# A change to a kernel

A Trainium2 kernel in raw Bass. Each change is traced through the code before it is run; then its result is given, and at the end why.

## The inputs

From the reference program:

~~~python
D_MODEL = 1024
BATCH = 1
SEQ = 2048
DEPTH = 1
DEC_BATCH = 1
DEC_SEQ = 256
PAST_LEN = 128
D_MIX = D_MODEL
D_HYENA = D_MIX // 2
HYENA_GROUPS = 8
HYENA_ORDER = 2
SHORT_CONV = 3
FILTER_BANDS = 16
FILTER_EMB = 1 + 2 * FILTER_BANDS
FILTER_HIDDEN = 64
N_DIR = 2
DECAY_MIN = -math.log(1e-2) / 1.5
DECAY_MAX = -math.log(1e-2) / 0.3
DECAY_SHIFT = 0.05
N_HEADS = 8
QK_NOPE = 64
QK_ROPE = 32
QK_HEAD = QK_NOPE + QK_ROPE
V_HEAD = 64
D_ATTN = N_HEADS * V_HEAD
Q_LORA = 256
KV_LORA = 128
ROPE_THETA = 10000.0
Q_BLOCK = 128
N_EXPERTS = 16
EC_CAPACITY = 2
D_EXPERT = 512
EPS = 1e-6
COL_HYENA = (HYENA_ORDER + 1) * D_HYENA
COL_Q = COL_HYENA + Q_LORA
COL_KV = COL_Q + KV_LORA
D_IN = COL_KV + QK_ROPE
kernel_name = "hymba_hyena_mla_ec_encoder"
~~~

The reference program's inputs, by name, type and shape:

~~~text
x_prompt: float32 [1, 2048, 1024]
x_sample: float32 [1, 256, 1024]
attn_norm: float32 [1, 1024]
w_in: float32 [1, 1024, 1952]
conv_w: float32 [1, 3, 1536]
conv_b: float32 [1, 1536]
filt_w1: float32 [1, 33, 64]
filt_b1: float32 [1, 64]
filt_w2: float32 [1, 64, 64]
filt_b2: float32 [1, 64]
filt_w3: float32 [1, 64, 2048]
filt_freq: float32 [1, 64]
filt_decay: float32 [1, 2, 2, 512]
hyena_bias: float32 [1, 2, 512]
q_a_norm: float32 [1, 256]
w_uq: float32 [1, 256, 768]
kv_a_norm: float32 [1, 128]
w_ukv: float32 [1, 128, 1024]
q_norm: float32 [1, 96]
k_norm: float32 [1, 96]
out_norm: float32 [1, 1024]
w_out: float32 [1, 1024, 1024]
mlp_norm: float32 [1, 1024]
w_router: float32 [1, 1024, 16]
w_gate: float32 [1, 16, 1024, 512]
w_up: float32 [1, 16, 1024, 512]
w_down: float32 [1, 16, 512, 1024]
~~~

## The kernel

This version passes the check below. Parts that the changes do not touch are left out, as marked.

~~~python
import math
from contextlib import ExitStack
import numpy as np
import concourse.bass as bass
from concourse import mybir
F32, F16, BF16 = mybir.dt.float32, mybir.dt.float16, mybir.dt.bfloat16
I32, U32 = mybir.dt.int32, mybir.dt.uint32
ALU = mybir.AluOpType
ACT = mybir.ActivationFunctionType
AX = mybir.AxisListType
P = 128
D = 1024
KD = D // P
GROUPS = (2048, 256)
T = sum(GROUPS)
NT = T // P
NTP = GROUPS[0] // P
DH = 512
CH = 3 * DH
QL, KVL, RD = 256, 128, 32
CM = QL + KVL + RD
NH, ND, QH, VH = 8, 64, 96, 64
E_N, FE = 16, 512
FEAT, FH = 33, 64
N2 = 64
EPS = 1e-6
CAPS = tuple(2 * n // E_N for n in GROUPS)
LG_GROUPS = 4
ROUNDS = 15
LG_ROWS = P // LG_GROUPS
LG_COLUMNS = (GROUPS[0] + 2 * GROUPS[1]) // LG_GROUPS
# ... lines 32 to 43 left out
    last = np.zeros((2, J // 2, N1, J, T1))
# ... lines 45 to 91 left out
    half = w * np.exp(-1j * np.pi * b / N1)
# ... lines 93 to 96 left out
        for at, sign in ((0, 1), (2, -1)):
            for m in range(2):
                out[at + m, j, 0, :, j], out[at + m, j, 1, :, j] = slots(w), slots(sign * other)
    for at, part in ((0, np.real), (2, np.imag)):
# ... lines 101 to 171 left out
TAKEN = []
def semaphores(nc, ctx, prefix):
    def sem(name):
        TAKEN.append(nc.alloc_semaphore(prefix + name))
        return TAKEN[-1]
# ... lines 177 to 188 left out
def copy_rows(eng, tile, ap, i, sem, store=False):
# ... lines 190 to 199 left out
def project(nc, io):
    W = T // 2
# ... lines 202 to 212 left out
    with ExitStack() as ctx:
        def sb(name, shape, dt=F32):
            return ctx.enter_context(nc.sbuf_tensor("pj_" + name, shape, dt))
        sem = semaphores(nc, ctx, "pj_")
        xT, xL = sb("xT", [P, KD, T], F16), sb("xL", [P, KD, T], F16)
# ... lines 218 to 227 left out
        eye = sb("eye", [P, P])
# ... lines 229 to 253 left out
        feats, arg, turns, h1, h2 = (view(R1, n * W, [2 * FEAT if n == 0 else P, W]) for n in range(5))
# ... lines 255 to 261 left out
        junk = squares[:, D + NH * VH:D + NH * VH + QL]
# ... lines 263 to 274 left out
        hT = [view(R2, 6656 + b * H2 * P, [QH, H2, P]) for b in range(2)]
        ps = ctx.enter_context(nc.psum_tensor("pj_ps", [P, 8, 512], F32))
# ... lines 277 to 279 left out
        pU = [ps[:, b, :] for b in range(2)]
# ... lines 281 to 284 left out
        pN = ps[:, 7, 3 * P:3 * P + 1]
# ... lines 286 to 297 left out
        x_turned, x_first, x_second = sem("x_turned"), sem("x_first"), sem("x_second")
# ... lines 299 to 318 left out
        def part_of(w, i):
            return w[:, i * KP:(i + 1) * KP, :]
        @block.sync
        def _(sp):
            copy_rows(sp, x[0], x_rows(0), 0, x_in[0])
            sp.dma_start(gainx, io["attn_norm"].to_broadcast([P, D])).then_inc(gain_in, 16)
            sp.dma_start(eye[:, :], io["tab_eye"]).then_inc(gain_in, 16)
# ... lines 326 to 445 left out
        def _(act):
# ... lines 447 to 451 left out
            def copy_xT(t):
                act.wait_ge(x_turned, t + 1)
                if t == 0:
                    act.wait_ge(x_sized, 3)
                for k in (slice(0, KD // 2), slice(KD // 2, KD)):
                    act.activation(xT[:, k, rows(t)], pX[t % 2][:, k, :], ACT.Copy, scale=x_scale[:, 0:1]).then_inc(x_first, 1)
            def copy_c(t):
# ... lines 459 to 461 left out
                act.activation(c[:, t, :], pC, ACT.Copy, scale=w_back["c"][:, 0:1]).then_inc(c_moved, 1)
# ... lines 463 to 473 left out
            def move_size(g):
                act.wait_ge(w_summed[g], 1)
                act.activation(w_each[g][:, :], pW[g], ACT.Copy, accum_out=w_size[g][:, 0:1]).then_inc(w_sized[g], 1)
# ... lines 477 to 482 left out
            def split_chunk(n):
# ... lines 484 to 487 left out
                act.activation(wH[n % 2][:, :, :], wch[:, :, :], ACT.Copy, scale=w_scale["u"][:, 0:1]).then_inc(wH_made, 1)
# ... lines 489 to 502 left out
            for i in range(C_PARTS):
                act.activation(part_of(wcH, i), part_of(wc, i), ACT.Copy, scale=w_scale["c"][:, 0:1]).then_inc(cH_made, 1)
# ... lines 505 to 549 left out
            def copy_cT(m):
# ... lines 551 to 553 left out
                act.activation(cT[m % 2][:, :, :], pT.rearrange("p (k t) -> p k t", k=3), ACT.Copy).then_inc(cT_ready, 1)
# ... lines 555 to 560 left out
            def move_k(m):
# ... lines 562 to 566 left out
                act.activation(v[m % 2], pK[:, :, ND:], ACT.Copy).then_inc(k_moved, 1)
# ... lines 568 to 574 left out
            def put(m, half):
                if half == 0 and m >= 2:
                    act.wait_ge(out_done[m % 2], 32 * (m // 2))
                for n in (2 * half, 2 * half + 1):
                    act.wait_ge(heads_turned, 4 * m + n + 1)
                    act.activation(hT[m % 2][:, 4 * n:4 * n + 4, :], pH[n % 2][0:QH, :, :], ACT.Copy).then_inc(hT_ready, 1)
                if half:
                    act.wait_ge(hT_ready, 4 * m + 4)
                    act.dma_start(io["QK"][:, :, rows(m)].rearrange("h d t -> d h t"), hT[m % 2]).then_inc(out_done[m % 2], 16)
# ... lines 584 to 621 left out
        def _(pe):
            def turn_x(t):
# ... lines 624 to 628 left out
                last.then_inc(x_turned, 1)
# ... lines 630 to 640 left out
            def add_squares(g, n):
                pe.wait_ge(w_squared[g], n)
                pe.matmul(pW[g], ones[:, :], w_sum[g][:, :], start=True, stop=True).then_inc(w_summed[g], 1)
# ... lines 644 to 656 left out
            for t in range(NT):
# ... lines 658 to 664 left out
                if t == 6:
                    pe.wait_ge(v_squared, 1)
                    pe.matmul(pN, ones[:, :], v_sq[:, :], start=True, stop=True).then_inc(v_summed, 1)
# ... lines 668 to 737 left out
        def _(dve):
            dve.memset(w1, 0.0).then_inc(cleared, 1)
            dve.memset(w2, 0.0).then_inc(cleared, 1)
            def norm(t):
# ... lines 742 to 744 left out
                if t >= 2:
                    dve.wait_ge(x_turned, t - 1)
# ... lines 747 to 752 left out
            def angles(n):
# ... lines 754 to 761 left out
                dve.tensor_scalar(turns, arg, 1 / (2 * math.pi), ROUND, ALU.mult, ALU.add).then_inc(f_chain, 1)
                dve.wait_ge(f_chain, at + 1)
                dve.tensor_scalar(turns, turns, ROUND, None, ALU.subtract).then_inc(f_chain, 1)
            def fold(n):
                at = F_STEPS * n + len(FCH) + 2
                for m, part in enumerate(TWO_PI):
                    dve.wait_ge(f_chain, at + m)
                    dve.scalar_tensor_tensor(arg, turns, -part, arg, ALU.mult, ALU.add).then_inc(f_chain, 1)
# ... lines 770 to 790 left out
            def bound_values():
                dve.wait_ge(v_summed, 1)
                dve.tensor_scalar(v_size[:, :], pN, KVL / V_MOST ** 2, 1e-30, ALU.mult, ALU.add).then_inc(v_sized, 1)
# ... lines 794 to 866 left out
            def add_squares(m):
                dve.wait_ge(heads_sq, m + 1)
                if m:
                    dve.wait_ge(with_eps2, 2 * m)
                for g in range(2):
                    heads = slice(NH * g, NH * g + NH)
                    dve.tensor_reduce(ss[:, heads], sq[:, heads, :], AX.X, ALU.add).then_inc(summed, 1)
            def norm_heads(m):
                xh = qk[m % 2]
                turn = xh[:, :, ND:]
# ... lines 877 to 888 left out
                dve.tensor_tensor(ra, turn, cos, ALU.mult).then_inc(chain, 1)
                dve.tensor_tensor(rb[:, :, 0:half], turn[:, :, half:], nsin, ALU.mult).then_inc(chain, 1)
                dve.tensor_tensor(rb[:, :, half:], turn[:, :, 0:half], sin, ALU.mult).then_inc(chain, 1)
                dve.wait_ge(chain, 7 * m + 7)
                dve.tensor_tensor(turn, ra, rb, ALU.add).then_inc(roped, 1)
# ... lines 894 to 924 left out
        at = (2 * d + order) * DH
        sp.dma_start(ahead["w3"][d * FH:(d + 1) * FH, :], io["filt_w3"][0, :, at:at + DH]).then_inc(landed, 16)
        sp.dma_start(ahead["decay"][:, d, :], io["filt_decay"][0, d, order:order + 1, :].to_broadcast([P, DH])).then_inc(landed, 16)
    for g, at in enumerate((0, NTP)):
# ... lines 929 to 937 left out
def attend(nc, io, z, ahead):
    L, LS = GROUPS
# ... lines 940 to 945 left out
    CW = 512
    NC = L // CW
# ... lines 948 to 970 left out
    with ExitStack() as ctx:
# ... lines 972 to 975 left out
        sem = semaphores(nc, ctx, "at_")
        eye = sb("eye", [P, P])
# ... lines 978 to 1044 left out
        def _(sp):
# ... lines 1046 to 1073 left out
            sp.dma_start(eye[:, :], io["tab_eye"]).then_inc(consts, 16)
# ... lines 1075 to 1157 left out
        def _(pe):
# ... lines 1159 to 1161 left out
            def slot(h, b, qb, j):
                if j == 0:
                    pe.wait_ge(split, SPLITS * h + pieces_until(("k", 0, qb if short(h) else NC - 1), ("q", 0, qb)))
# ... lines 1165 to 1177 left out
            def lead(h, b, qb, at):
                for j in slots_of(h, at):
                    slot(h, b, qb, j)
                if at == last_in(h):
                    pe.wait_ge(max_ready, NQ * h + qb + 1)
                    pe.transpose(pM[0][0:TQ, 0:P], mx[:, :], eye[:, :]).then_inc(max_turned, 1)
# ... lines 1184 to 1242 left out
        def _(dve):
# ... lines 1244 to 1257 left out
            def slot(h, qb, j):
# ... lines 1259 to 1266 left out
                dve.tensor_reduce(mxs[:, j // NC, j % NC:j % NC + 1], pM[j % 2][:, :], AX.X, ALU.max).then_inc(pM_free, 1)
# ... lines 1268 to 1375 left out
def first_stage(nc, io, s, order):
# ... lines 1377 to 1380 left out
    with ExitStack() as ctx:
# ... lines 1382 to 1385 left out
        sem = semaphores(nc, ctx, f"fs{order}_")
# ... lines 1387 to 1396 left out
        if closes:
            gin, zb, biased_y = sb("gin", [P, GB, 2, DH]), sb("zb", [P, DH]), sb("biased_y", [P, DH])
            pY = ps("pY")
# ... lines 1400 to 1475 left out
        def _(act):
# ... lines 1477 to 1490 left out
            def lag(i):
                b = i % 2
                if closes:
# ... lines 1494 to 1496 left out
                    act.activation(a[:, b, 0, :], pZ[:, 0, :], ACT.Copy).then_inc(z_moved, 1)
                if i >= 2:
                    act.wait_ge(a_out[b], 16 * (i // 2))
                for m in range(2):
                    act.wait_ge(a_made, 2 * i + m + 1)
                    act.activation(a[:, b, 2 + m, :], pA[m][:, i % AB, :], ACT.Copy).then_inc(a_moved, 1)
# ... lines 1503 to 1577 left out
        def _(dve):
# ... lines 1579 to 1584 left out
            def step(i):
# ... lines 1586 to 1593 left out
                if closes:
# ... lines 1595 to 1598 left out
                    dve.tensor_tensor(biased_y[:, :], pY[:, i % 2, :], zb[:, :], ALU.add).then_inc(closed, 1)
# ... lines 1600 to 1640 left out
def spectrum_products(nc, io, s, order):
# ... lines 1642 to 1648 left out
    with ExitStack() as ctx:
# ... lines 1650 to 1653 left out
        sem = semaphores(nc, ctx, f"sp{order}_")
# ... lines 1655 to 1661 left out
        xs = sb("xs", [P, 2, DH])
# ... lines 1663 to 1725 left out
        def _(act):
# ... lines 1727 to 1736 left out
            def move_x(n):
# ... lines 1738 to 1740 left out
                act.activation(xs[:, n % 2, :], pX[n % 2][:, :], ACT.Copy, scale=TAB_SCALE ** -2).then_inc(x_moved, 1)
            act.wait_ge(summed, 1)
            act.activation(each[:, 0:NT], pSum[:, 0:NT], ACT.Copy, accum_out=total[:, 0:1]).then_inc(totalled, 1)
            act.activation(each[:, NT:], pSum[:, NT:], ACT.Copy, accum_out=total[:, 1:2]).then_inc(totalled, 1)
# ... lines 1745 to 1841 left out
def merge(nc, io, s):
# ... lines 1843 to 1846 left out
    with ExitStack() as ctx:
# ... lines 1848 to 1851 left out
        sem = semaphores(nc, ctx, "mg_")
# ... lines 1853 to 1866 left out
        eye = sb("eye", [P, P])
# ... lines 1868 to 1871 left out
        junk = sb("junk", [P, D], BF16)
# ... lines 1873 to 1880 left out
        xT = s["hidden"][:, LG_COLUMNS:LG_COLUMNS + D].rearrange("p (k t) -> p k t", k=KD)
        pY, pX = ps("pY", [P, KD, P]), ps("pX", [P, KD, P])
        pU, pL, pV = ps("pU", [P, D]), ps("pL", [P, LG_ROWS]), ps("pV", [P, DH])
        eye_in, mgain_in, wr_cleared, wr_in = sem("eye_in"), sem("mgain_in"), sem("wr_cleared"), sem("wr_in")
# ... lines 1885 to 1896 left out
        x_turned, xT_ready, routed, lg_ready = sem("x_turned"), sem("xT_ready"), sem("routed"), sem("lg_ready")
# ... lines 1898 to 1911 left out
        def _(sp):
# ... lines 1913 to 1921 left out
            sp.dma_start(eye[:, :], io["tab_eye"]).then_inc(eye_in, 16)
# ... lines 1923 to 2009 left out
        def _(act):
# ... lines 2011 to 2029 left out
            def copy_xT(t):
                act.wait_ge(x_turned, t + 1)
                if t:
                    act.wait_ge(routed, t)
                for h in range(2):
                    act.activation(xT[:, 4 * h:4 * h + 4, :], pX[:, 4 * h:4 * h + 4, :], ACT.Copy).then_inc(xT_ready, 1)
            def copy_logits(t):
# ... lines 2037 to 2045 left out
                act.activation(to, of, ACT.Copy, scale=x_back[:, 0:1]).then_inc(lg_ready, 1)
            def high_x(t):
# ... lines 2048 to 2050 left out
                act.activation(parts[t % 2][:, 0, :], xn[:, t % 2, :], ACT.Copy).then_inc(x_high, 1)
# ... lines 2052 to 2055 left out
            def square_x(t):
# ... lines 2057 to 2065 left out
                act.activation(junk[:, :], x2[:, b, :], ACT.Square, scale=D ** -0.5, accum_out=mx[:, b:b + 1]).then_inc(x_squared, 1)
            def high_w(i):
# ... lines 2068 to 2070 left out
                act.activation(wH[i], places[i], ACT.Copy, scale=scaled_gain[:, i // 2:i // 2 + 1]).then_inc(wH_made, 1)
            act.wait_ge(w_summed, 1)
            act.activation(w_each[:, :], pW, ACT.Copy, scale=MOST ** -2, accum_out=w_size[:, 0:1]).then_inc(w_sized, 1)
# ... lines 2074 to 2108 left out
        def _(pe):
# ... lines 2110 to 2124 left out
            def turn_x(t):
# ... lines 2126 to 2132 left out
                last.then_inc(x_turned, 1)
# ... lines 2134 to 2161 left out
            pe.wait_ge(eye_in, 16)
# ... lines 2163 to 2179 left out
        def _(dve):
# ... lines 2181 to 2199 left out
            def add(t):
# ... lines 2201 to 2205 left out
                for h in range(2):
                    dve.scalar_tensor_tensor(x2[:, b, h * 512:(h + 1) * 512], pU[:, h * 512:(h + 1) * 512], w_back[:, 0:1],
                                             x[:, b, h * 512:(h + 1) * 512], ALU.mult, ALU.add).then_inc(added, 1)
            def norm_x(t):
                b = t % 2
                dve.wait_ge(root_x, t + 1)
                if t >= 2:
                    dve.wait_ge(x_turned, t - 1)
# ... lines 2214 to 2221 left out
            def leave_y(t):
                for h in range(2):
                    k = slice(4 * h, 4 * h + 4)
                    dve.wait_ge(yT_ready, 2 * t + h + 1)
                    dve.scalar_tensor_tensor(yL[t % 2][:, k, :], pY[:, k, :], Y_SCALE, yT[t % 2][:, k, :],
# ... lines 2227 to 2257 left out
SLOT_TILES = ((0, 0, P), (0, P, P), (1, 0, CAPS[1]))
NTOK = sum(n for _, _, n in SLOT_TILES)
PARTS = P // CAPS[1]
DOWN_ORDER = (0, 2, 1)
W_PARTS = 4
D_PARTS = 2
def moe(nc, io):
    with ExitStack() as ctx:
        def sb(name, dt=F32):
            return ctx.enter_context(nc.sbuf_tensor("mo_" + name, [P, len(SLOT_TILES), E_N], dt))
        chosen = {"gather": sb("gather", I32), "scatter": sb("scatter", I32)}
        sem = semaphores(nc, ctx, "mo_")
        weights = {"raw": ctx.enter_context(nc.sbuf_tensor("mo_raw", [P, 2, KD, FE], F32)),
                   "sums": ctx.enter_context(nc.sbuf_tensor("mo_sums", [P, W_PARTS], F32)),
                   "ones": ctx.enter_context(nc.sbuf_tensor("mo_ones", [P, P], F32)),
                   "tiny": ctx.enter_context(nc.sbuf_tensor("mo_tiny", [P, 2], F32)),
                   "size": ctx.enter_context(nc.sbuf_tensor("mo_size", [P, 4 + W_PARTS], F32)),
                   "x_scale": ctx.enter_context(nc.sbuf_tensor("mo_x_scale", [P, 1], F32))}
        for name, shape, dt in (("hi", [P, 2, KD, FE], F16), ("lo", [P, 2, KD, FE], F16), ("scale", [P, 1], F32)):
            weights[name] = [ctx.enter_context(nc.sbuf_tensor(f"mo_{name}{b}", shape, dt)) for b in range(2)]
        weights["down"] = ctx.enter_context(nc.sbuf_tensor("mo_down", [P, FE // P, D], F32))
        weights["down_in"] = [sem(f"down_in{i}") for i in range(D_PARTS)]
        weights["raw_in"] = [sem(f"raw_in{i}") for i in range(W_PARTS)]
# ... lines 2281 to 2284 left out
def load_gate_up(eng, io, weights, e, i):
    rows = slice(i % 2 * D // 2, (i % 2 + 1) * D // 2)
    in_ = io[("w_gate", "w_up")[i // 2]][0, e, rows, :]
    eng.dma_start(part_of(weights["raw"], i), in_.rearrange("(k p) f -> p k f", p=P)).then_inc(weights["raw_in"][i], 16)
def part_of(w, i):
    g, half = divmod(i, 2)
    return w[:, g, half * KD // 2:(half + 1) * KD // 2, :]
def square_part(act, weights, e, i, junk):
    act.wait_ge(weights["raw_in"][i], 16 * e + 16)
    if i == 0 and not (isinstance(e, int) and e == 0):
        act.wait_ge(weights["summed"], e)
    act.activation(junk, part_of(weights["raw"], i), ACT.Square, scale=1 / MOST,
                   accum_out=weights["sums"][:, i:i + 1]).then_inc(weights["squared"], 1)
def add_squares(pe, weights, out, e):
    pe.wait_ge(weights["squared"], W_PARTS * e + W_PARTS)
    if not (isinstance(e, int) and e == 0):
        pe.wait_ge(weights["sized"], e)
    pe.matmul(out, weights["ones"][:, :], weights["sums"][:, :], start=True, stop=True).then_inc(weights["summed"], 1)
def move_size(act, weights, total, e):
    act.wait_ge(weights["summed"], e + 1)
    if not (isinstance(e, int) and e == 0):
        act.wait_ge(weights["floored"], e)
    act.activation(weights["size"][:, 4:], total, ACT.Copy, accum_out=weights["size"][:, 0:1]).then_inc(weights["sized"], 1)
def find_scale(pool, weights, e, b):
    size, tiny = weights["size"], weights["tiny"]
    pool.wait_ge(weights["sized"], e + 1)
    if not (isinstance(e, int) and e == 0):
        pool.wait_ge(weights["powered"], e)
    pool.tensor_tensor(size[:, 1:2], size[:, 0:1], tiny[:, 0:1], ALU.add).then_inc(weights["floored"], 1)
    pool.wait_ge(weights["floored"], e + 1)
    if not early(e):
        pool.wait_ge(weights["lo_made"], W_PARTS * (e - 1))
    pool.tensor_tensor(weights["scale"][b][:, :], size[:, 1:2], tiny[:, 1:2], ALU.pow).then_inc(weights["powered"], 1)
def make_hi(act, weights, e, b, i):
    if i == 0:
        act.wait_ge(weights["powered"], e + 1)
        act.wait_ge(weights["squared"], W_PARTS * e + W_PARTS)
    act.activation(part_of(weights["hi"][b], i), part_of(weights["raw"], i), ACT.Copy, scale=weights["scale"][b][:, 0:1]
                   ).then_inc(weights["hi_made"], 1)
def make_lo(eng, weights, e, b, i):
    eng.wait_ge(weights["hi_made"], W_PARTS * e + i + 1)
    eng.scalar_tensor_tensor(part_of(weights["lo"][b], i), part_of(weights["raw"], i), weights["scale"][b][:, 0:1],
                             part_of(weights["hi"][b], i), ALU.mult, ALU.subtract).then_inc(weights["lo_made"], 1)
# ... lines 2328 to 2333 left out
def choose(nc, io, chosen, weights):
    NC, NJ = len(SLOT_TILES), NTP // 4 + 1
# ... lines 2336 to 2339 left out
    assert LG_GROUPS == 4 and GROUPS == (NP * P, NS * H) and CAPS == (2 * P, P // PARTS) and E_N == 16
    with ExitStack() as ctx:
# ... lines 2342 to 2345 left out
        sem = semaphores(nc, ctx, "ch_")
        eye = sb("eye", [P, P])
# ... lines 2348 to 2353 left out
        upto, sooner = (order[:, :].bitcast(F16)[:, n * P:(n + 1) * P] for n in range(2))
        same16 = sb("same16", [P, 8], F16)
        ones, eights = sb("ones", [P, P], F16), sb("eights", [P, P], F16)
        keep = [sb(f"keep{b}", [P, 2, 4, E_N], I32) for b in range(2)]
        cand = sb("cand", [P, 2, 3, E_N], I32)
        mask, mask_s = sb("mask", [P, NP, 3, E_N], F16), sb("mask_s", [P, NS, 3, E_N], F16)
        over, tied = sb("over", [P, NP + NS, E_N], F16), sb("tied", [P, NP + NS, E_N], F16)
        allowed, taken = sb("allowed", [P, NP + NS, E_N], F16), sb("taken", [P, NP + NS, E_N], F16)
        nothing = sb("nothing", [P, 2, E_N], F16)
        over_sum, tied_sum, taken_sum = sb("over_sum", [P, 2, E_N], F16), sb("tied_sum", [P, 4, E_N], F16), sb("taken_sum", [P, 4, E_N], F16)
        slot, slot_a, slot_b = (sb(n, [P, NP + NS, E_N], I32) for n in ("slot", "slot_a", "slot_b"))
        at_a, at_b = (sb(n, [P, NP + NS, E_N], F16) for n in ("at_a", "at_b"))
        in_a, in_b = (sb(n, [P, NP + NS, 2, 16, 8], F16) for n in ("in_a", "in_b"))
        own, listed = sb("own", [P, 2, 2, 16, 8]), sb("listed", [P, 2, 2, 16])
        spread = sb("spread", [P, NC, 2, 8, 16], F16)
        token = sb("token", [P, NC, E_N])
        pT = ps("pT", [P, 8, 4, LG_ROWS])[:, 8 - NJ:, :, :]
        logits = pT[:, :, :, 0:E_N]
        pN = ps("pN", [P, 512])
        pC = ps("pC", [P, 512])[:, 0:2 * 3 * E_N].rearrange("p (g j e) -> p g j e", g=2, j=3)
        pP = ps("pP", [P, 512])
        before, before_s = pP[:, 0:NP * E_N].rearrange("p (t e) -> p t e", e=E_N), pP[0:H, NP * E_N:(NP + NS) * E_N].rearrange("p (t e) -> p t e", e=E_N)
        pO = [ps(f"pO{g}", [P, 512])[:, 0:2 * P].rearrange("p (s b e) -> p s b e", s=2, b=16) for g in range(2)]
        pF = ps("pF", [P, 512])[:, 0:NC * E_N].rearrange("p (c e) -> p c e", c=NC)
# ... lines 2378 to 2388 left out
        def _(sp):
            sp.dma_start(eye[:, :], io["tab_eye"]).then_inc(loaded, 16)
# ... lines 2391 to 2395 left out
            for i in range(W_PARTS):
# ... lines 2397 to 2405 left out
            for i in range(W_PARTS):
# ... lines 2407 to 2411 left out
        def _(pool):
            pool.memset(ones[:, :], 1.0).then_inc(ones_made, 1)
            pool.memset(eights[:, :], float(CAPS[0] // CAPS[1])).then_inc(ones_made, 1)
            pool.memset(slot[:, :, :], 0).then_inc(ones_made, 1)
            pool.memset(nothing[:, :, :], 0.0).then_inc(ones_made, 1)
            pool.memset(weights["ones"][:, :], 1.0).then_inc(consts, 1)
            pool.wait_ge(consts, 1)
            pool.memset(weights["tiny"][:, 0:1], 1e-30).then_inc(consts, 1)
            pool.wait_ge(consts, 2)
# ... lines 2421 to 2427 stand in the diff
            pe.transpose(pT[:, 0, :, :].rearrange("p q e -> p (q e)"), lg[:, GROUPS[0] // LG_GROUPS:], eye[:, :])
            for n in range(4):
                last = pe.transpose(pT[:, 1:NJ, n, :], lg[:, n * P:(n + 1) * P], eye[:, :])
            last.then_inc(turned, 1)
# ... lines 2432 to 2464 left out
            for n in range(ROUNDS):
                count(n)
                if n == ROUNDS // 4:
                    add_squares(pe, weights, pN[:, 0:W_PARTS], 0)
# ... lines 2469 to 2480 left out
            last.then_inc(spotted, 1)
            pe.wait_ge(spread_made, 1)
            for c in range(NC):
                for g in range(2):
# ... lines 2485 to 2491 stand in the diff
            act.activation(ex[:, :, :, :], ex[:, :, :, :], ACT.Exp).then_inc(exps, 1)
            for i in range(W_PARTS):
                square_part(act, weights, 0, i, part_of(weights["hi"][0], i))
            move_size(act, weights, pN[:, 0:W_PARTS], 0)
            for i in range(W_PARTS):
                make_hi(act, weights, 0, 0, i)
            square_part(act, weights, 1, 0, part_of(weights["hi"][1], 0))
            act.wait_ge(tabs_in, 48)
            act.wait_ge(in_b_made, 1)
            for t in range(NP + NS):
# ... lines 2502 to 2510 stand in the diff
                ins.then_inc(sem, 1)
                dve.wait_ge(sem, n)
            over_experts = lambda x: x.unsqueeze(3).to_broadcast([P, NJ, 4, E_N])
# ... lines 2514 to 2524 left out
            def low_piece(n):
                i, k = divmod(n, 4)
                raw, hi, lo = (part_of(w, i)[:, k, :] for w in (weights["raw"], weights["hi"][0], weights["lo"][0]))
                dve.wait_ge(weights["hi_made"], i + 1)
                made = dve.scalar_tensor_tensor(lo, raw, weights["scale"][0][:, 0:1], hi, ALU.mult, ALU.subtract)
                if k == 3:
                    made.then_inc(weights["lo_made"], 1)
            def narrow(n):
# ... lines 2533 to 2549 left out
                dve.scalar_tensor_tensor(as_float(now[:, :, 1:, :]), pC, float(CAPS[0]), as_float(cand[:, :, :, :]), ALU.is_ge, ALU.mult
# ... lines 2551 to 2575 left out
            for p, t, of, g in lines:
                dve.scalar_tensor_tensor(allowed[p, t, :], (before, before_s)[g], float(CAPS[g]), tied[p, t, :], ALU.is_le, ALU.mult
# ... lines 2578 to 2583 left out
            for n in range(LOW_ROUNDS + 4, 4 * W_PARTS):
# ... lines 2585 to 2611 left out
            for c in range(NC):
# ... lines 2613 to 2621 left out
def experts(nc, io, chosen, weights):
    NC = len(SLOT_TILES)
    FT = FE // P
    starts = [sum(n for _, _, n in SLOT_TILES[:c]) for c in range(NC)]
    with ExitStack() as ctx:
# ... lines 2627 to 2630 left out
        sem = semaphores(nc, ctx, "ex_")
        hi, lo, wd = weights["hi"], weights["lo"], weights["down"]
        x_scale, scale, tiny = weights["x_scale"], weights["scale"], weights["tiny"]
        now_g = [sb(f"now_g{b}", [P, NC], I32) for b in range(2)]
        shares = [sb(f"shares{b}", [P, NC, E_N]) for b in range(2)]
        gates = [sb(f"gates{b}", [P, NC]) for b in range(2)]
        now_s = [sb(f"now_s{b}", [P, NC], I32) for b in range(2)]
        now_w = [sb(f"now_w{b}", [P, NC]) for b in range(2)]
        xs = [[sb(f"xs{b}{c}", [P, D]) for c in range(2)] for b in range(2)]
        x_both = [sb(f"x_both{b}", [P, 2 * KD, NTOK], F16) for b in range(2)]
        xT, xL = ([x[:, m * KD:(m + 1) * KD, :] for x in x_both] for m in range(2))
        both, back = sb("both", [P, 1]), [sb(f"back{b}", [P, 1]) for b in range(2)]
        si = sb("si", [P, 2, NTOK])
        hT = sb("hT", [P, FT, NTOK])
        hH, hL = sb("hH", [P, FT, NTOK], F16), sb("hL", [P, FT, NTOK], F16)
        wdH, wdL = sb("wdH", [P, FT, D], F16), sb("wdL", [P, FT, D], F16)
        junk, h_junk = sb("junk", [P, KD // 2 * FE], BF16), sb("h_junk", [P, NTOK], BF16)
        h_sums, h_size, h_scale = sb("h_sums", [P, FT]), sb("h_size", [P, 2 + FT]), sb("h_scale", [P, 1])
        d_sums, d_size, d_scale = sb("d_sums", [P, D_PARTS]), sb("d_size", [P, 2 + D_PARTS]), sb("d_scale", [P, 1])
        y_both, y_back = sb("y_both", [P, 1]), sb("y_back", [P, 1])
        ys = [[sb(f"ys{b}{c}", [P, D]) for c in range(NC)] for b in range(2)]
        for b in range(2):
            xs[b].append(ys[b][2][2 * CAPS[1]:3 * CAPS[1], :])
# ... lines 2654 to 2659 stand in the diff
        part = ys[0][2][CAPS[1]:2 * CAPS[1], 0:512]
        ticks = sem("ticks")
        listed_g, placed, gated = sem("listed_g"), sem("placed"), sem("gated")
        shared = [sem(f"shared{b}") for b in range(2)]
        gathered = [sem(f"gathered{b}") for b in range(2)]
        multiplied, backed = sem("multiplied"), sem("backed")
        x_turned, gate_made, up_made = [sem(f"x_turned{b}") for b in range(2)], sem("gate_made"), sem("up_made")
# ... lines 2667 to 2670 left out
            sem("d_squared"), sem("d_summed"), sem("d_sized"), sem("d_floored"), sem("d_powered"))
        hH_made, hL_made, dH_made, dL_made = sem("hH_made"), sem("hL_made"), sem("dH_made"), sem("dL_made")
        y_multiplied, y_backed = sem("y_multiplied"), sem("y_backed")
        scattered, halved = sem("scattered"), sem("halved")
# ... lines 2675 to 2680 stand in the diff
            with eng.Fori(1, E_N // 2 - 1) as i:
                step(2 * i, 0, 2)
                step(2 * i + 1, 1, 2)
            step(E_N - 2, 0, 1)
            step(E_N - 1, 1, 0)
# ... lines 2686 to 2692 stand in the diff
                    sp.dma_start_transpose(x_both[b][:, :, starts[c]:starts[c] + n], xs[b][c][0:n, :].bitcast(F16)
                                           ).then_inc(x_turned[b], 16)
            def step(e, b, more):
                if more:
                    turn(e + 1, 1 - b)
                if more == 2:
                    for i in range(W_PARTS):
                        sp.wait_ge(weights["lo_made"], W_PARTS * e + W_PARTS + i + 1)
                        load_gate_up(sp, io, weights, e + 2, i)
                if more:
# ... lines 2703 to 2709 stand in the diff
        def _(pool):
            pool.memset(mark[:, :], 0.0).then_inc(ticks, 1)
            pool.wait_ge(ticks, 1)
            def tick(n):
                pool.wait_ge(ticks, n + 1)
                pool.tensor_tensor(mark[:, 1:2], mark[:, 0:1], mark[:, 0:1], ALU.add).then_inc(ticks, 1)
# ... lines 2716 to 2728 stand in the diff
                                            ).then_inc(shared[b], 16)
            def scatter(e, b, left):
                if not begins(e):
                    pool.wait_ge(scattered, 16 * NC * e)
                for i, c in enumerate(DOWN_ORDER):
                    g, _, n = SLOT_TILES[c]
                    pool.wait_ge(y_ready, 2 * NC * e + 2 * i + 2)
                    tick((NC + 1) * (e + 1) - left + i)
# ... lines 2737 to 2739 left out
            def scale_h(e):
# ... lines 2741 to 2743 left out
                if not begins(e):
                    pool.wait_ge(y_backed, e)
                pool.tensor_tensor(h_scale[:, :], h_size[:, 1:2], tiny[:, 1:2], ALU.pow).then_inc(h_powered, 1)
            def scale_d(e):
# ... lines 2748 to 2750 left out
                if not begins(e):
                    pool.wait_ge(y_backed, e)
                pool.tensor_tensor(d_scale[:, :], d_size[:, 1:2], tiny[:, 1:2], ALU.pow).then_inc(d_powered, 1)
            def step(e, b, more):
                if not begins(e):
# ... lines 2756 to 2758 left out
                if not begins(e):
                    scatter(e - 1, 1 - b, 2 - more)
                scale_d(e)
# ... lines 2762 to 2767 stand in the diff
            scatter(E_N - 1, 1, 3)
            pool.wait_ge(scattered, 16 * NC * E_N)
        @block.scalar
        def _(act):
            def gate(e, b, f):
# ... lines 2773 to 2775 left out
                if not (begins(e) and f < 2):
                    act.wait_ge(h_ready, FT * e + f - 1)
                act.activation(si[:, f % 2, :], pG[f % 2][:, 0:NTOK], ACT.Silu, scale=back[b][:, 0:1]).then_inc(silued, 1)
            def square_h(e, f):
                act.wait_ge(h_ready, FT * e + f + 1)
                if f == 0 and not begins(e):
# ... lines 2782 to 2784 left out
                act.activation(h_junk[:, :], hT[:, f, :], ACT.Square, scale=1 / MOST, accum_out=h_sums[:, f:f + 1]
                               ).then_inc(h_squared, 1)
            def move_h(e):
                act.wait_ge(h_summed, e + 1)
                if not begins(e):
                    act.wait_ge(h_floored, e)
                act.activation(h_size[:, 2:], pH, ACT.Copy, accum_out=h_size[:, 0:1]).then_inc(h_sized, 1)
            def high_h(e):
                act.wait_ge(h_powered, e + 1)
                if not begins(e):
                    act.wait_ge(y_made, 2 * NC * e)
                act.activation(hH[:, :, :], hT[:, :, :], ACT.Copy, scale=h_scale[:, 0:1]).then_inc(hH_made, 1)
            def square_d(e, i, more):
                act.wait_ge(weights["down_in"][i], 16 * e + 16)
                if i == 0 and not begins(e):
                    act.wait_ge(d_summed, e)
                    if more:
                        act.wait_ge(weights["squared"], W_PARTS * e + 2 * W_PARTS)
                if i or not (begins(e) or more):
                    act.wait_ge(d_squared, D_PARTS * e + i)
                act.activation(junk[:, :].rearrange("p (k f) -> p k f", f=D), down_part(wd, i), ACT.Square, scale=1 / MOST,
                               accum_out=d_sums[:, i:i + 1]).then_inc(d_squared, 1)
            def move_d(e):
                act.wait_ge(d_summed, e + 1)
                if not begins(e):
                    act.wait_ge(d_floored, e)
                act.activation(d_size[:, 2:], pD, ACT.Copy, accum_out=d_size[:, 0:1]).then_inc(d_sized, 1)
            def square_w(e, i):
                if i == 0:
                    act.wait_ge(d_squared, D_PARTS * e - D_PARTS)
                else:
                    act.wait_ge(weights["squared"], W_PARTS * e + i)
                square_part(act, weights, e, i, junk[:, :].rearrange("p (k f) -> p k f", f=FE))
            def high_w(e, b, i):
                if i % 2 == 0 and not (isinstance(e, int) and e == 1):
                    act.wait_ge((gate_made, up_made)[i // 2], FT * (e - 1))
                make_hi(act, weights, e, b, i)
            def step(e, b, more):
                if more:
                    high_w(e + 1, 1 - b, 0)
                if not begins(e):
# ... lines 2826 to 2831 left out
                if not begins(e):
# ... lines 2833 to 2847 left out
                gate(e, b, 2)
                if more == 2:
                    square_w(e + 2, 3)
                square_h(e, 2)
# ... lines 2852 to 2857 stand in the diff
            high_h(E_N - 1)
        @block.tensor
        def _(pe):
            def product(e, b, f, g, more=0):
                out, done, free = ((pG, gate_made, silued), (pU, up_made, h_ready))[g]
                if not (begins(e) and f < 2):
                    pe.wait_ge(free, FT * e + f - 1)
                if f == 1 and g and not begins(e):
                    pe.wait_ge(y_ready, 2 * NC * (e - 1) + 4)
                if f == 0 and not g and not begins(e) and more:
                    pe.wait_ge(weights["sized"], e + 2)
                if f == 1 and not g and not begins(e):
# ... lines 2870 to 2872 left out
                if f == 0:
                    pe.wait_ge(weights["lo_made"], W_PARTS * e + 2 * g + 2)
                for k in range(KD):
                    for w, x in ((hi, xT), (hi, xL), (lo, xT)):
                        last = pe.matmul(out[f % 2][:, 0:NTOK], w[b][:, g, k, f * P:(f + 1) * P], x[b][:, k, :],
                                         start=(k == 0 and w is hi and x is xT), stop=(k == KD - 1 and w is lo))
                last.then_inc(done, 1)
            def add_h(e):
                pe.wait_ge(h_squared, FT * e + FT)
                if not begins(e):
                    pe.wait_ge(h_sized, e)
                pe.matmul(pH, weights["ones"][:, :], h_sums[:, :], start=True, stop=True).then_inc(h_summed, 1)
            def add_d(e):
                pe.wait_ge(d_squared, D_PARTS * e + D_PARTS)
                if not begins(e):
                    pe.wait_ge(d_sized, e)
                pe.matmul(pD, weights["ones"][:, :], d_sums[:, :], start=True, stop=True).then_inc(d_summed, 1)
            def down(e):
# ... lines 2891 to 2893 left out
                def of_prompt(c):
                    n = SLOT_TILES[c][2]
                    for half in range(2):
                        if not begins(e):
                            pe.wait_ge(y_ready, 2 * NC * (e - 1) + 4 * c + 1 + half)
                        for f in range(FT):
                            for m, (h, w) in enumerate(pairs):
                                last = pe.matmul(pY[c][0:n, half * 512:(half + 1) * 512], h[:, f, starts[c]:starts[c] + n],
# ... lines 2902 to 2905 left out
                at, n = starts[2], CAPS[1]
                for r in range(2):
                    for m, (h, w) in enumerate(pairs):
                        for j in range(4):
                            f, half = 2 * (j // 2) + r, j % 2
                            last = pe.matmul(pU[1][n * j:n * j + n, :], h[:, f, at:at + n],
                                             w[:, f, half * 512:(half + 1) * 512], start=(r == 0 and m == 0),
                                             stop=(r == 1 and m == 2))
                            if r and m == 2 and j >= 2:
# ... lines 2915 to 2921 stand in the diff
                product(e, b, 0, 1)
                product(e, b, 1, 0)
                if not begins(e):
                    down(e - 1)
                add_d(e)
                product(e, b, 1, 1)
                product(e, b, 2, 0)
                product(e, b, 2, 1)
                if more == 2:
# ... lines 2931 to 2936 stand in the diff
        @block.vector
        def _(dve):
            def place_gather(e, b):
                dve.tensor_copy(now_g[b][:, :], chosen["gather"][:, :, bass.ds(e, 1)].rearrange("p c e -> p (c e)")
                                ).then_inc(listed_g, 1)
            def keep_gates(e, b):
# ... lines 2943 to 2946 left out
                dve.tensor_copy(gates[b][0:CAPS[1], 2:3], shares[b][0:CAPS[1], 2, bass.ds(e, 1)]).then_inc(gated, 1)
            def place(e, b):
# ... lines 2949 to 2951 left out
                if not early(e):
                    dve.wait_ge(scattered, 16 * NC * (e - 1))
# ... lines 2954 to 2958 left out
                dve.tensor_scalar(now_w[b][0:CAPS[1], 2:3], gates[b][0:CAPS[1], 2:3], y_back[0:CAPS[1], 0:1], None,
                                  ALU.mult).then_inc(placed, 1)
            def find_back(e, b):
                dve.wait_ge(weights["powered"], e + 1)
                if not begins(e):
# ... lines 2964 to 2969 left out
            def close(e, b, f):
                dve.wait_ge(silued, FT * e + f + 1)
                dve.wait_ge(up_made, FT * e + f + 1)
                if f == 0 and not begins(e):
                    dve.wait_ge(hL_made, e)
                dve.scalar_tensor_tensor(hT[:, f, :], pU[f % 2][:, 0:NTOK], back[b][:, 0:1], si[:, f % 2, :],
                                         ALU.mult, ALU.mult).then_inc(h_ready, 1)
            def low_h(e):
                dve.wait_ge(hH_made, e + 1)
                dve.scalar_tensor_tensor(hL[:, :, :], hT[:, :, :], h_scale[:, 0:1], hH[:, :, :], ALU.mult, ALU.subtract
                                         ).then_inc(hL_made, 1)
            def high_d(e, i):
                if i == 0:
                    dve.wait_ge(d_powered, e + 1)
                    if not begins(e):
                        dve.wait_ge(y_made, 2 * NC * e)
# ... lines 2986 to 2990 left out
            def leave_sample(e, b):
                n = SLOT_TILES[2][2]
                for h in range(2):
                    half = slice(h * 512, (h + 1) * 512)
                    dve.wait_ge(y_made, 2 * NC * e + h + 3)
                    dve.wait_ge(y_ready, 2 * NC * e + h + 2)
                    dve.tensor_scalar(part[0:n, :], pU[1][n * h:n * h + n, :], now_w[b][0:n, 2:3], None, ALU.mult
                                      ).then_inc(halved, 1)
                    dve.wait_ge(halved, 2 * e + h + 1)
                    dve.scalar_tensor_tensor(ys[b][2][0:n, half], pU[1][n * (2 + h):n * (2 + h) + n, :],
                                             now_w[b][0:n, 2:3], part[0:n, :], ALU.mult, ALU.add).then_inc(y_ready, 1)
            def leave(e, b, c, h):
                n, half = SLOT_TILES[c][2], slice(h * 512, (h + 1) * 512)
                dve.wait_ge(y_made, 2 * NC * e + 4 * c + h + 1)
                dve.tensor_scalar(ys[b][c][0:n, half], pY[c][0:n, half], now_w[b][0:n, c:c + 1], None, ALU.mult
                                  ).then_inc(y_ready, 1)
            def step(e, b, more):
                last, other = e - 1, 1 - b
                goes = not begins(e)
# ... lines 3010 to 3036 left out
                low_d(e, 0)
                close(e, b, 2)
                low_d(e, 1)
# ... lines 3040 to 3046 stand in the diff
            dve.wait_ge(placed, 2 * E_N)
            for h in range(2):
                leave(E_N - 1, 1, 0, h)
# ... lines 3050 to 3085 left out
def build(nc, io, phases=PHASES):
# ... lines 3087 to 3095 left out
    io = {name: nc.dram_tensor("in_" + name, laid_shape(name), F32, kind="ExternalInput").ap() for name in INPUTS}
    for name, a in tables().items():
        arrays[name] = a
        io[name] = nc.dram_tensor(name, a.shape, F32, kind="ExternalInput").ap()
    for name, shape in SCRATCH.items():
        io[name] = nc.dram_tensor("s_" + name, shape, F32, kind="Internal").ap()
    for name, L in (("y_prompt", GROUPS[0]), ("y_sample", GROUPS[1])):
        io[name] = nc.dram_tensor(name, (1, L, D), F32, kind="ExternalOutput").ap()
# ... lines 3104 to 3106 left out
~~~

## The check

Each version is built for the chip and then run in the instruction-level simulator with its race detector on. The run must end, and the outputs must be finite and agree with the reference within bounds. A version can fail by a data race, a semaphore race, a deadlock, NaN or inf, wrong values, a read of memory that it has not written, or a refusal by the build. The simulator fills memory that was never written with NaN and refuses most reads of bytes that still belong to an earlier tile.

## Change 1, to the kernel above

~~~diff
--- before.py
+++ after.py
@@ -2421,7 +2421,6 @@
             pool.memset(weights["tiny"][:, 1:2], -0.5).then_inc(consts, 1)
             pool.wait_ge(consts, 3)
             find_scale(pool, weights, 0, 0)
-            find_scale(pool, weights, 1, 1)
         @block.tensor
         def _(pe):
             pe.wait_ge(loaded, 32)
@@ -2485,7 +2484,6 @@
                     last = pe.matmul(pF[:, c, 8 * g:8 * g + 8], spread[:, c, g, :, :].rearrange("p a b -> p (a b)"), same16[:, :],
                                      start=True, stop=True)
             last.then_inc(found, 1)
-            add_squares(pe, weights, pN[:, 0:W_PARTS], 1)
         @block.scalar
         def _(act):
             act.wait_ge(chain, 2)
@@ -2502,9 +2500,6 @@
                 n = P if t < NP else H
                 spots = in_b[0:n, t, :, :, :].rearrange("p g b e -> p (g b e)")
                 act.activation(spots, spots, ACT.Copy, scale=ids[0:n, t:t + 1]).then_inc(numbered, 1)
-            for i in range(1, W_PARTS):
-                square_part(act, weights, 1, i, part_of(weights["hi"][1], i))
-            move_size(act, weights, pN[:, 0:W_PARTS], 1)
         @block.vector
         def _(dve):
             def step(ins, sem, n):
@@ -2654,6 +2649,13 @@
         pG = [ps(f"pG{r}", [P, 512]) for r in range(2)]
         pU = [ps(f"pU{r}", [P, 512]) for r in range(2)]
         pY = [ps(f"pY{c}", [P, D]) for c in range(2)]
+        first_turned = [[pY[c][:, half * 512:(half + 1) * 512].bitcast(F16).rearrange("p (k t) -> p k t", t=P) for half in range(2)]
+                        for c in range(2)]
+        first_turned.append([pU[half][:, :].bitcast(F16)[:, 0:KD * CAPS[1]].rearrange("p (k t) -> p k t", t=CAPS[1])
+                             for half in range(2)])
+        eye, eye16 = hT[:, 0, 0:P], junk[:, 0:P].bitcast(F16)
+        eye_in, eye_made, first_made = sem("eye_in"), sem("eye_made"), [sem(f"first_made{c}") for c in range(NC)]
+        first_in, first_high, first_low = [sem(f"first_in{c}") for c in range(NC)], sem("first_high"), sem("first_low")
         pN = pG[0][:, NTOK:NTOK + W_PARTS]
         pH, pD = (pG[1][:, at:at + n] for at, n in ((NTOK, FT), (NTOK + 4, D_PARTS)))
         mark = sb("mark", [P, 2])
@@ -2675,6 +2677,8 @@
         block = ctx.enter_context(nc.Block())
         def begins(e):
             return isinstance(e, int) and e == 0
+        def turns(e, b):
+            return 24 * e + 24 * b
         def over_experts(eng, step):
             step(0, 0, 2)
             step(1, 1, 2)
@@ -2686,7 +2690,7 @@
         @block.sync
         def _(sp):
             def turn(e, b):
-                sp.wait_ge(gathered[b], 24 * e - 24 * b + 48)
+                sp.wait_ge(gathered[b], turns(e, b))
                 if e >= 2:
                     sp.wait_ge(up_made, FT * (e - 1))
                 for c, (_, _, n) in enumerate(SLOT_TILES):
@@ -2703,7 +2707,7 @@
                     for i in range(D_PARTS):
                         sp.wait_ge(dL_made, D_PARTS * e + i + 1)
                         load_down(sp, io, weights, e + 1, i)
-            turn(0, 0)
+            sp.dma_start(eye, io["tab_eye"]).then_inc(eye_in, 16)
             for e in range(E_N):
                 step(e, e % 2, 2 if e < E_N - 2 else E_N - 1 - e)
         @block.gpsimd
@@ -2716,13 +2720,17 @@
             def gather(e, b):
                 pool.wait_ge(listed_g, e + 1)
                 if not early(e):
-                    pool.wait_ge(x_turned[b], 24 * e - 24 * b)
+                    if isinstance(e, int) and e == 2:
+                        for made in first_made:
+                            pool.wait_ge(made, 1)
+                    else:
+                        pool.wait_ge(x_turned[b], turns(e - 2, b))
                     pool.wait_ge(gated, e - 1)
                 tick(e if isinstance(e, int) and e < 3 else (NC + 1) * e - 9)
                 for c, (_, _, n) in enumerate(SLOT_TILES):
                     pool.indirect_dma_start(out=xs[b][c][0:n, :], out_offset=None, in_=io["XN"],
                                             in_offset=bass.IndirectOffsetOnAxis(ap=now_g[b][0:n, c:c + 1], axis=0)
-                                            ).then_inc(gathered[b], 16)
+                                            ).then_inc(first_in[c] if begins(e) else gathered[b], 16)
                 for c, (_, _, n) in enumerate(SLOT_TILES):
                     pool.indirect_dma_start(out=shares[b][0:n, c, :], out_offset=None, in_=io["AF"],
                                             in_offset=bass.IndirectOffsetOnAxis(ap=now_g[b][0:n, c:c + 1], axis=0)
@@ -2762,6 +2770,7 @@
                 if more == 2:
                     find_scale(pool, weights, e + 2, b)
             gather(0, 0)
+            find_scale(pool, weights, 1, 1)
             gather(1, 1)
             over_experts(pool, step)
             scale_h(E_N - 1)
@@ -2852,6 +2861,12 @@
                 if more == 2:
                     move_size(act, weights, pN, e + 2)
                 gate(e, b, 3)
+            for i in range(1, W_PARTS):
+                square_part(act, weights, 1, i, part_of(weights["hi"][1], i))
+            move_size(act, weights, pN, 1)
+            for c, (_, _, n) in enumerate(SLOT_TILES):
+                act.wait_ge(first_made[c], 1)
+                act.activation(xT[0][:, :, starts[c]:starts[c] + n], first_turned[c][0], ACT.Copy).then_inc(first_high, 1)
             over_experts(act, step)
             square_h(E_N - 1, 3)
             move_h(E_N - 1)
@@ -2915,7 +2930,11 @@
                                 last.then_inc(y_made, 1)
                 of_prompt(1)
             def step(e, b, more):
-                pe.wait_ge(x_turned[b], 24 * e - 24 * b + 48)
+                if begins(e):
+                    pe.wait_ge(first_high, NC)
+                    pe.wait_ge(first_low, NC)
+                else:
+                    pe.wait_ge(x_turned[b], turns(e, b))
                 product(e, b, 0, 0, more)
                 if not begins(e):
                     add_h(e - 1)
@@ -2931,6 +2950,15 @@
                     add_squares(pe, weights, pN, e + 2)
                 product(e, b, 3, 0)
                 product(e, b, 3, 1)
+            pe.wait_ge(eye_made, 1)
+            for c, (_, _, n) in enumerate(SLOT_TILES):
+                at = 2 * CAPS[1] if c == 2 else 0
+                pe.wait_ge(first_in[c], 16)
+                for k in range(2 * KD):
+                    last = pe.transpose(first_turned[c][k // KD][:, k % KD, :], xs[0][c][0:n, :].bitcast(F16)[:, k * P:(k + 1) * P], eye16[at:at + n, at:at + n])
+                last.then_inc(first_made[c], 1)
+                if c == 0:
+                    add_squares(pe, weights, pN, 1)
             over_experts(pe, step)
             add_h(E_N - 1)
             down(E_N - 1)
@@ -3040,7 +3068,12 @@
                 close(e, b, 3)
             place_gather(0, 0)
             place_gather(1, 1)
+            dve.wait_ge(eye_in, 16)
+            dve.tensor_copy(eye16, eye).then_inc(eye_made, 1)
             find_back(0, 0)
+            for c, (_, _, n) in enumerate(SLOT_TILES):
+                dve.wait_ge(first_made[c], 1)
+                dve.tensor_copy(xL[0][:, :, starts[c]:starts[c] + n], first_turned[c][1]).then_inc(first_low, 1)
             over_experts(dve, step)
             low_h(E_N - 1)
             place(E_N - 1, 1)
~~~

### Trace

1. The diff, hunk by hunk.
- `choose`, pool: drops `find_scale(..., 1, 1)` (`sized`, `powered`, `floored`).
- `choose`, pe: drops `add_squares(..., 1)`.
- `choose`, act: drops `square_part` e=1, i=1..3 and `move_size` e=1.
- `experts`: adds F16 PSUM views `first_turned` (pY[0], pY[1], pU[0], pU[1]), `eye` in `hT[:, 0, 0:P]`, `eye16` in `junk[:, 0:P]`, and new semaphores.
- `turns(e, b) = 24*e + 24*b`; the sp `turn` waits on it.
- sp: `turn(0, 0)` is replaced by the DMA of `eye`.
- pool `gather`: new waits; expert 0 increments `first_in[c]`; `find_scale(1, 1)` sits between the gathers.
- act prologue: squares, `move_size` from `pN`, copies into `xT[0]`.
- pe: new `step` waits; prologue transposes and `add_squares(pN, 1)`.
- dve prologue: `eye16` cast, copies into `xL[0]`.

2. `gathered` counts. Each gather adds 3 × 16 = 48. `gathered[0]` now counts e = 2, 4, …, so it is 24e after e. `gathered[1]` counts e = 1, 3, …, so it is 24(e+1). `turns` gives 48 (e=1), 48 (e=2), 96 (e=3), 336 (e=14, seven gathers) and 384 (e=15, eight gathers). All match.

3. `x_turned` counts. With `turn(0, 0)` gone the pattern is the same, and pe's wait matches. Pool waits `turns(e-2, b)`: e=3 gives 48, e=4 gives 48, e=15 gives 336 (turns 1..13, seven). Can `gather(2, ·)` miss the `isinstance` branch? `step(0, 0, 2)` and `step(1, 1, 2)` are static, the loop starts at e=2, and the `tick` expression already treats e<3 as static. In the static branch, `first_made` covers the PE reads of `xs[0]`. The call site of `gather` in `step` is left out.

4. Weight counters for e=1. `choose` leaves `squared` = 5, `summed` = 1, `sized` = 1. Act raises `squared` to 8 after `raw_in[i] ≥ 32`. PE, after c=0, waits `squared ≥ 8` and `sized ≥ 1`, then sets `summed` = 2. Act then sets `sized` = 2, pool sets `floored` and `powered` to 2. Is there a cycle? PE's c=0 needs `first_in[0]` from `gather(0, 0)`, issued before `find_scale`, and `eye_made`, which needs only the sp DMA. Act's waits on `first_made` come after `move_size`, and PE's c=1, 2 wait on nothing from act. No cycle forms. `make_hi` overwrites the scratch `hi[1]` only after `squared ≥ 8`.

5. Delay of `gather(1, 1)`. It now follows `find_scale(1, 1)`, whose waits step 4 satisfies. `tick(1)` still follows `tick(0)` on pool. `find_back(0, 0)` waits `powered ≥ 1`, met in `choose`; the increment to 2 comes later in the same producer's order.

6. PSUM banks. The allocations are pG 2 banks, pU 2 and pY 2 × 2, so 8 in all. Act reads `first_turned[c][0]` while dve reads `first_turned[c][1]`. For c=0, 1 these are the two banks of pY[c], and for c=2 they are pU[0] and pU[1]. PE writes another c's banks meanwhile. `pN` is in pG[0]: PE writes it, act reads it after `summed ≥ 2`, and `product(0, 0, 0, 0)` writes pG[0] only after `first_high ≥ 3`, which act increments after `move_size` in its queue. The Trainium skill ("PSUM — Partial Sum Buffer") states that collisions concern two engines on one bank and quadrant, and that the ScalarE queue is strict FIFO. All later pU and pY matmuls follow `first_high ≥ 3` and `first_low ≥ 3`, so no bank is shared at once.

7. Transpose shapes. For c=0 the input is [128, 128] F16 and the output [128, 128]; 8 × 128 × 2 B = 2048 B, one bank. For c=2, `xs[0][2]` is `ys[0][2][64:96]`, the input is [32, 128] from partition 64, `eye16[64:96, 64:96]` starts at the same partition, and the output is [128, 32]. The same page says 2-byte transposes write the input dtype as aligned pairs; the runs are even and aligned (64 B steps). The data is already F16, so the passage is exact for finite values, and k = 0..7 goes to `xT`, 8..15 to `xL`, as `x_both` is split. Are row tiles an issue? The c=2 transposes use a different row tile but write different banks from c=0, 1.

8. `eye` in `hT`. The DMA writes it, and dve reads it after `eye_in ≥ 16`. Dve's `close(0, 0, 0)` overwrites `hT[:, 0, :]` after `silued` and `up_made`, which descend from PE after `eye_made`. The pair is ordered.

9. `eye16` in `junk`. Dve writes it, and PE reads it in all 48 transposes, the last marked by `first_made[2]`. The next writers of `junk` are act's `square_d` and `square_w`, which cover all 2048 columns. The prologue squares use `hi[1]` instead. Act waits `first_made[c]` for all c before `over_experts`, so every PE read is complete before act writes `junk`. Dve's write precedes through `eye_made` → PE → `first_made`.

10. `xT[0]` and `xL[0]` against later turns. `turn(2, 0)` waits `up_made ≥ 4`, which follows PE's waits on both copy counters. `xs[0][2]` aliases partitions 64:96 of `ys[0][2]`; `part` (32:64) and the outputs (0:32) are disjoint.

11. Prologue neighbours on act. `square_part` i=1..3 write disjoint `sums` columns and `hi[1]` parts. Column 0 was written in `choose`, after `summed ≥ 1`; columns 1..3 were last read by `add_squares` e=0, which ended in the earlier block. In step 0, `square_w(2, 0)` waits `summed ≥ 2` and `d_squared ≥ 2`; `square_d(0, 0)` begins without a wait on `squared`, but the prologue no longer-shared scratch is `hi[1]`, not `junk`. `move_size` e=1 waits `floored ≥ 1` before rewriting `size`.

12. Reuse of `pN`. The e=2 `add_squares` waits `sized ≥ 2`. In `choose`, the sp loads into `raw` for e=1 are in lines left out, as is any final wait there on them; act's `raw_in ≥ 32` wait covers their use, and `weights` stays allocated across both blocks. The semaphore total cannot be formed from the printed lines; ten are added.

13. Weighing. Counts match on the first, middle and last trips, no cycle forms, and banks are disjoint. The riskiest new access is the PE read of `eye16` inside `junk` before act reuses it, closed by `act.wait_ge(first_made[c], 1)`. Residual risk lies in the builder's handling of the F16 PSUM views and in omitted lines. The version is forecast to pass.

Verdict before the run: it passes the check (chance of passing: 70 in 100).

### Result

The version passed the check. It also gave the right result on a Trainium2 chip.

## Why change 1 passed

A near version failed with a data race:

~~~text
PsumBankConflict: PSUM bank conflict (core 0): Activation READ(ex_pU1) and the earlier DVE READ(ex_pU1) both use PSUM bank 3, partitions 0-31, and nothing orders them: the earlier instruction is DVE instruction #2263 and engine Activation is only synchronized with DVE instructions through #2258.
Prior Instruction I-32906 : DVE TensorCopy wait:S[ex_first_made2]>=1 out=[dt.float16@ex_x_both0_set+2560:[[4608, 128], [288, 8], [1, 32]]] in=[dt.float16@ex_pU1_set+256:[[1024, 128], [1, 256]]]  update:S[ex_first_low]++1
[cut]
~~~

From that version to this one:

~~~diff
--- before.py
+++ after.py
@@ -2650,6 +2650,8 @@
         pU = [ps(f"pU{r}", [P, 512]) for r in range(2)]
         pY = [ps(f"pY{c}", [P, D]) for c in range(2)]
-        first_turned = [pY[c][:, :].bitcast(F16).rearrange("p (k t) -> p k t", t=P) for c in range(2)]
-        first_turned.append(pU[1][:, :].bitcast(F16)[:, 0:2 * KD * CAPS[1]].rearrange("p (k t) -> p k t", t=CAPS[1]))
+        first_turned = [[pY[c][:, half * 512:(half + 1) * 512].bitcast(F16).rearrange("p (k t) -> p k t", t=P) for half in range(2)]
+                        for c in range(2)]
+        first_turned.append([pU[half][:, :].bitcast(F16)[:, 0:KD * CAPS[1]].rearrange("p (k t) -> p k t", t=CAPS[1])
+                             for half in range(2)])
         eye, eye16 = hT[:, 0, 0:P], junk[:, 0:P].bitcast(F16)
         eye_in, eye_made, first_made = sem("eye_in"), sem("eye_made"), [sem(f"first_made{c}") for c in range(NC)]
@@ -2865,5 +2867,5 @@
             for c, (_, _, n) in enumerate(SLOT_TILES):
                 act.wait_ge(first_made[c], 1)
-                act.activation(xT[0][:, :, starts[c]:starts[c] + n], first_turned[c][:, 0:KD, :], ACT.Copy).then_inc(first_high, 1)
+                act.activation(xT[0][:, :, starts[c]:starts[c] + n], first_turned[c][0], ACT.Copy).then_inc(first_high, 1)
             over_experts(act, step)
             square_h(E_N - 1, 3)
@@ -2954,5 +2956,5 @@
                 pe.wait_ge(first_in[c], 16)
                 for k in range(2 * KD):
-                    last = pe.transpose(first_turned[c][:, k, :], xs[0][c][0:n, :].bitcast(F16)[:, k * P:(k + 1) * P], eye16[at:at + n, at:at + n])
+                    last = pe.transpose(first_turned[c][k // KD][:, k % KD, :], xs[0][c][0:n, :].bitcast(F16)[:, k * P:(k + 1) * P], eye16[at:at + n, at:at + n])
                 last.then_inc(first_made[c], 1)
                 if c == 0:
@@ -3072,5 +3074,5 @@
             for c, (_, _, n) in enumerate(SLOT_TILES):
                 dve.wait_ge(first_made[c], 1)
-                dve.tensor_copy(xL[0][:, :, starts[c]:starts[c] + n], first_turned[c][:, KD:, :]).then_inc(first_low, 1)
+                dve.tensor_copy(xL[0][:, :, starts[c]:starts[c] + n], first_turned[c][1]).then_inc(first_low, 1)
             over_experts(dve, step)
             low_h(E_N - 1)
~~~

The weak place is the unloading of `first_turned`. Act and dve both wait only on `first_made[c]`, and no semaphore orders their two copies, so the halves must lie in different PSUM banks. The Trainium skill ("PSUM — Partial Sum Buffer") states that two engines on one bank and quadrant collide even when both only read, and even on disjoint columns. The message applies the same rule.

For c = 0, 1 each half is 8 × 128 × 2 B = 2048 B, one bank of `pY[c]`, in both versions. For c = 2 a half is only 512 B.

The near version packed both halves into `pU[1]` with `[:, 0:2 * KD * CAPS[1]]`. Its message names the dve copy: the input `ex_pU1_set+256` is the second half (8 × 32 = 256), and the output `+2560` = 8 × 288 + 256 is `xL[0]` at `starts[2]`. The Activation instruction's own line is cut from the message; the only printed act instruction of the near version that reads `pU[1]` is the copy into `xT[0]`.

This version builds the c = 2 views from `pU[half]`, so act reads `pU[0]` and dve reads `pU[1]`. `pe.wait_ge(first_high, NC)` and `pe.wait_ge(first_low, NC)` hold the later matmuls into those banks until both copies are complete. The near version on a chip: not run.

The trace in hindsight. The forecast was right. Step 6 decided it by placing the c = 2 readers in `pU[0]` and `pU[1]`.

Step 4 is false in "PE's c=1, 2 wait on nothing from act": they follow `add_squares(pe, weights, pN, 1)`, which waits for `squared ≥ 8` from act. No cycle forms, because act's squares precede its `first_made` waits.

Step 13 named `eye16` in `junk` as the riskiest access; the near version's failure points to the bank split instead.

Step 3 rested on the left-out call site of `gather`, and step 12 on the left-out `raw` loads. The pass settles both, along with the doubt about the F16 PSUM views and the semaphore total.

To carry over. When ScalarE and VectorE unload two parts of one PE result after the same semaphore in raw Bass, compute the bank of each part for every tile size. A small tile can put both parts in one bank, where two unordered reads conflict.
